# A change to a kernel

A Trainium2 kernel in raw Bass. Each change is traced through the code before it is run; then its result is given, and at the end why.

## The inputs

From the reference program:

~~~python
D_MODEL = 1024
BATCH = 1
SEQ = 512
DEPTH = 1
DEC_BATCH = 8
DEC_SEQ = 4
PAST_LEN = 4096
PAGE_SIZE = 128
N_HEADS_M = 4
HEAD_DIM_M = 256
D_MLSTM = N_HEADS_M * HEAD_DIM_M
MLSTM_CHUNK = 64
POOL_WINDOWS = (2, 4, 8, 16)
N_POOL_GROUPS = 4
POOL_GROUP_DIM = 128
D_POOL = N_POOL_GROUPS * POOL_GROUP_DIM
POOL_BUF = 15
N_EXPERTS = 16
N_EXPERT_GROUPS = 4
EXPERTS_PER_GROUP = N_EXPERTS // N_EXPERT_GROUPS
TOP_K = 2
D_EXPERT = 512
N_IN = 4 * D_MLSTM + 2 * N_HEADS_M + D_POOL + 2 * D_MODEL
ALPHA = (2 * DEPTH) ** 0.25
BETA = (8 * DEPTH) ** -0.25
LN_EPS = 1e-5
kernel_name = "xlstm_pool_moe_hybrid_step"
_drawn_inputs = setup_inputs
def setup_inputs(seed: int = 0) -> dict:
    key = jax.random.key(seed)
    ks = jax.random.split(key, 24)
    nrm = jax.random.normal
    H, dh = N_HEADS_M, HEAD_DIM_M
    forget_bias = jnp.linspace(3.0, 6.0, H)[None, :] + 0.1 * nrm(ks[7], (DEPTH, H))
    input_bias = 0.1 * nrm(ks[8], (DEPTH, H))
    return {
        "x_prompt": nrm(ks[0], (BATCH, SEQ, D_MODEL), jnp.float32),
        "x_sample": nrm(ks[1], (DEC_BATCH, DEC_SEQ, D_MODEL), jnp.float32),
        "state_C": nrm(ks[2], (DEPTH, DEC_BATCH, H, dh, dh), jnp.float32) * dh ** -0.5,
        "state_n": 0.5 * nrm(ks[3], (DEPTH, DEC_BATCH, H, dh), jnp.float32),
        "state_m": 0.5 * nrm(ks[4], (DEPTH, DEC_BATCH, H), jnp.float32),
        "state_pool": nrm(ks[5], (DEPTH, DEC_BATCH, POOL_BUF, D_POOL), jnp.float32),
        "w_in": nrm(ks[6], (DEPTH, D_MODEL, N_IN), jnp.float32) * D_MODEL ** -0.5,
        "b_gate": jnp.concatenate([input_bias, forget_bias], axis=-1).astype(jnp.float32),
        "hn_gain": 1.0 + 0.02 * nrm(ks[9], (DEPTH, H, dh), jnp.float32),
        "w_pool": nrm(ks[10], (DEPTH, N_POOL_GROUPS, POOL_GROUP_DIM, POOL_GROUP_DIM), jnp.float32) * POOL_GROUP_DIM ** -0.5,
        "pool_scale": 1.0 + 0.1 * nrm(ks[11], (DEPTH, D_POOL), jnp.float32),
        "w_proj_a": nrm(ks[12], (DEPTH, D_MLSTM, D_MODEL), jnp.float32) * D_MLSTM ** -0.5,
        "w_proj_b": nrm(ks[13], (DEPTH, D_POOL, D_MODEL), jnp.float32) * D_POOL ** -0.5,
        "w_out": nrm(ks[14], (DEPTH, D_MODEL, D_MODEL), jnp.float32) * (BETA * D_MODEL ** -0.5),
        "ln1_g": 1.0 + 0.02 * nrm(ks[15], (DEPTH, D_MODEL), jnp.float32),
        "ln1_b": 0.02 * nrm(ks[16], (DEPTH, D_MODEL), jnp.float32),
        "ln2_g": 1.0 + 0.02 * nrm(ks[17], (DEPTH, D_MODEL), jnp.float32),
        "ln2_b": 0.02 * nrm(ks[18], (DEPTH, D_MODEL), jnp.float32),
        "w_router": nrm(ks[19], (D_MODEL, N_EXPERTS), jnp.float32) * D_MODEL ** -0.5,
        "b_router": 0.01 * nrm(ks[20], (N_EXPERTS,), jnp.float32),
        "w_e_gate": nrm(ks[21], (DEPTH, N_EXPERTS, D_MODEL, D_EXPERT), jnp.float32) * D_MODEL ** -0.5,
        "w_e_up": nrm(ks[22], (DEPTH, N_EXPERTS, D_MODEL, D_EXPERT), jnp.float32) * D_MODEL ** -0.5,
        "w_e_down": nrm(ks[23], (DEPTH, N_EXPERTS, D_EXPERT, D_MODEL), jnp.float32) * (BETA * D_EXPERT ** -0.5),
    }
def setup_inputs(seed=0):
    import zlib
    import numpy as np
    out = dict(_drawn_inputs(seed))
    spreads = {}
    factors = {}
    for name, (base, spread) in spreads.items():
        noise = np.random.default_rng([zlib.crc32(name.encode()), seed]).standard_normal(out[name].shape)
        drawn = base * np.exp(spread * noise) if base else spread * noise
        out[name] = __import__('jax').numpy.asarray(drawn.astype(out[name].dtype))
    for name, factor in factors.items():
        out[name] = (out[name] * factor).astype(out[name].dtype)
    return out
~~~

## The kernel

This version passes the check below. Parts that the changes do not touch are left out, as marked.

~~~python
from contextlib import ExitStack
import concourse.bass as bass
from concourse import mybir
ALU = mybir.AluOpType
ACT = mybir.ActivationFunctionType
F32 = mybir.dt.float32
F32R = mybir.dt.float32r
BF16 = mybir.dt.bfloat16
I32 = mybir.dt.int32
U32 = mybir.dt.uint32
AX = mybir.AxisListType
P = 128
DM = 1024
SEQ, DB, DT = 512, 8, 4
NS = DB * DT
N = SEQ + NS
PT = SEQ // P
NT = PT + 1
HALF = N // 2
H, DH = 4, 256
NG, GD, BUF = 4, 128, 15
NE, EG, DE = 16, 4, 512
KT = DM // P
VW = DH + 2
ALPHA = 2.0 ** 0.25
# ... lines 26 to 29 left out
ROWS = [P] * PT + [NS]
# ... lines 31 to 43 left out
def _wide_order():
# ... lines 45 to 59 left out
    order += [("XT", NT - 1)]
    return {unit: i for i, unit in enumerate(order)}
Z = _wide_order()
J_WO = Z["WO", 0]
T_COL, T_SIL, T_N, T_HEAD, T_POOL, T_PREV, T_POUT, T_NOUT, T_LOGIT, T_POS = (
# ... lines 65 to 71 stand in the diff
        self.sem, self.base, self.count, self.per, self.turn = sem, 0, 0, 0, 0
    def value(self):
        return self.turn * self.per + (self.base + self.count) if self.per else self.base + self.count
    def mark(self, ins):
        ins.then_inc(self.sem, 1)
# ... lines 77 to 80 left out
    def end(self, turns):
        assert self.count == self.per, (self.count, self.per)
        self.base, self.count, self.per, self.turn = self.base + self.per * turns, 0, 0, 0
def build(nc, consts, x_prompt, x_sample, state_C, state_n, state_m, state_pool, w_in, b_gate, hn_gain, w_pool,
          pool_scale, w_proj_a, w_proj_b, w_out, ln1_g, ln1_b, ln2_g, ln2_b, w_router, b_router, w_e_gate, w_e_up,
          w_e_down, y_prompt, y_sample, C_prompt, n_prompt, m_prompt, pool_prompt, C_sample, n_sample, m_sample,
          pool_sample):
    ctx = ExitStack()
    sems = {}
    def sem(name):
# ... lines 91 to 96 stand in the diff
    cursor = [at0]
    WIDTH = {F32: 4, F32R: 4, BF16: 2, I32: 4, U32: 4}
    def place(name, shape, dt, offset):
        return nc.alloc_sbuf_tensor_at(name, shape, dt, offset=offset)
# ... lines 101 to 105 left out
    def keep(name, shape, dt=F32):
        t = place(name, shape, dt, cursor[0])
        cursor[0] += size(shape, dt)
        return t
# ... lines 110 to 113 left out
    def lay(start, end, *items):
        out = []
        for name, shape, dt in items:
            out.append(place(name, shape, dt, start))
            start += size(shape, dt)
        assert start <= end, (items[-1][0], start - end)
        return out
# ... lines 121 to 130 left out
    seq4 = keep("seq4", [P, 2])
    rep4 = keep("rep4", [H, 3, P])
    wm = keep("wm", [P, H, 2])
    gain = keep("gain", [P, KT])
    pscale = keep("pscale", [P, NG])
# ... lines 136 to 143 stand in the diff
    den = keep("den", [P, 2, NT])
    hst = keep("hst", [P, NT, 6])
    hmv = keep("hmv", [P, NT, 2])
    hve = keep("hve", [P, NT])
    hrs = keep("hrs", [P, NT])
# ... lines 149 to 159 left out
    XW = KT * N + 96
    r_xt = region(2 * XW * 4)
    r_ht = region(KT * N * 4)
    r1 = region(73088)
    end = cursor[0]
    assert end <= limit, (end - limit)
    r_moe = r1 + 31744
    XT_END, HT_END = r_xt + 2 * XW * 4, r1
    x_hi, x_lo = lay(r_xt, XT_END, ("x_hi", [P, XW], F32R), ("x_lo", [P, XW], F32R))
    (ht,) = lay(r_ht, HT_END, ("ht", [P, KT, N], F32))
    (xn,) = lay(r1, end, ("xn", [P, NT, DM], F32))
    li, lf, bcum, g_r, m_r, mt, nm, em = lay(r_ht, HT_END, *[(f"row_{n}", [H, N], F32) for n in
                                             ("li", "lf", "b", "g", "m", "mt", "nm", "em")])
    w_r = lf
# ... lines 174 to 182 stand in the diff
    r_sg = r1 + 13568 + size([P, NT, VW])
    sg0, sg1, sg2, sg3, wp, spn = lay(
        r_sg, r_moe, ("sg0", [P, N], F32), ("sg1", [P, N], F32), ("sg2", [P, N], F32), ("sg3", [P, N], F32),
        ("wp", [P, NG, GD], F32), ("spn", [DB * BUF, NG * GD], F32))
    sga, sgb = lay(r_moe, end, ("sga", [P, N], F32), ("sgb", [P, N], F32))
# ... lines 188 to 201 left out
    x1, lng, lnb = lay(r_xt, XT_END, ("x1", [P, NT, DM], F32), ("lng", [P, DM], F32), ("lnb", [P, DM], F32))
# ... lines 203 to 211 left out
    rsm, rk, before_b, ones_b, gates_ab, dest_f, dx, cnt_v, ovf, incl, obase, zero16, idx_f, ovx, tok_bf, dest_i, idx_i, idx_c, ctl = lay(
# ... lines 213 to 218 left out
    xg0, xg1, xgh0, xgh1, xgl0, xgl1, gs, hs, ys0, ys1, oh2 = lay(
        r_moe, end, ("xg0", [P, DM], F32), ("xg1", [P, DM], F32), ("xgh0", [P, KT, P], F32R),
        ("xgh1", [P, KT, P], F32R), ("xgl0", [P, KT, P], F32R), ("xgl1", [P, KT, P], F32R), ("gs", [P, DE], F32),
        ("hs", [P, DE], F32), ("ys0", [P, DM], F32), ("ys1", [P, DM], F32), ("oh2", [P, 2, NT, P], BF16))
    lg, pr, tmp_r, sel, gate, pos = lay(
# ... lines 224 to 229 stand in the diff
    def expert_slot(n):
        s = n % EXPERT_SLOTS
        return (split_hi[:, s, :], split_lo[:, s, :]) if s < SPLIT_SLOTS else (last_hi[:], last_lo[:])
    ya_rows = place("ya_rows", [P, PT, DM], F32, at_hi)
    ya_last = place("ya_last", [P, DM], F32, at_lo)
# ... lines 235 to 237 left out
    psum = ctx.enter_context(nc.psum_tensor("psum", [P, 8, 512], F32))
# ... lines 239 to 244 left out
    def narrow(j):
        return psum[:, 4 + j % 2, :]
    def halves(j):
        return wide(j)[:, :, 0:HALF]
    id_in, cst_in, par_in, gate_in, wg_in, nn_in, spn_in, wp_in, x1in, ln_in, wr_in = (
        sem(n) for n in (
            "id_in", "cst_in", "par_in", "gate_in", "wg_in", "nn_in", "spn_in", "wp_in", "x1in", "ln_in", "wr_in"))
# ... lines 252 to 257 stand in the diff
    z_done, t_done, h_done = sem("z_done"), sem("t_done"), sem("h_done")
    z_free = [sem("z_free0"), sem("z_free1")]
    t_free = [sem("t_free0"), sem("t_free1")]
    h_free = [sem(f"h_free{i}") for i in range(4)]
    x_done, x_lo_ok = sem("x_done"), sem("x_lo_ok")
    x_hi_ok, wgh_ok, wgl_ok, wgz_ok = (sem(n) for n in ("x_hi_ok", "wgh_ok", "wgl_ok", "wgz_ok"))
    dve, act, pool = sem("dve_step"), sem("act_step"), sem("pool_step")
# ... lines 265 to 273 stand in the diff
                         "gl_ok", ))
    mt2_ok, mix_ok, mxh_ok, mxl_ok = (
        sem(n) for n in ("mt2_ok", "mix_ok", "mxh_ok", "mxl_ok"))
    lv_ok, lr_ok, x1_out, x1_ok = (sem(n) for n in ("lv_ok", "lr_ok", "x1_out", "x1_ok"))
    sh_ok, se_ok, sel_ok, slot_ok, oh_ok, ix_done, idx_ok, xa_ok, bf_ok = (
        sem(n) for n in ("sh_ok", "se_ok", "sel_ok", "slot_ok", "oh_ok", "ix_done", "idx_ok", "xa_ok", "bf_ok"))
    xt_done, xgh_ok, xgl_ok, w_used, sig_ok, hs_ok, hi_done, hth_ok, htl_ok, ya_ok, yd_ok, y_out = (
        sem(n) for n in ("xt_done", "xgh_ok", "xgl_ok", "w_used", "sig_ok", "hs_ok", "hi_done", "hth_ok",
                         "htl_ok", "ya_ok", "yd_ok", "y_out"))
    g_in = [sem("g_in0"), sem("g_in1")]
    ys_out = [sem("ys_out0"), sem("ys_out1")]
    oh2_ok, ix2_done, ix2_ok, held_ok = (sem(n) for n in ("oh2_ok", "ix2_done", "ix2_ok", "held_ok"))
    y15_out, last_out = sem("y15_out"), sem("last_out")
    ya_in = [sem(f"ya_in{i}") for i in range(NT)]
    yb_in = [sem(f"yb_in{i}") for i in range(NT)]
    xal_ok, dve_tail = sem("xal_ok"), sem("dve_tail")
    dg_ok, xa2_ok, pc_ok, pf_ok = (sem(n) for n in ("dg_ok", "xa2_ok", "pc_ok", "pf_ok"))
    v2_ok, r2_ok, n2_ok, bias_out = (sem(n) for n in ("v2_ok", "r2_ok", "n2_ok", "bias_out"))
# ... lines 292 to 294 left out
    def z_evacuated(eng, j):
        eng.wait_ge(z_free[j % 2], j // 2 + 1)
    def t_room(eng, j):
        if j >= 2:
            eng.wait_ge(t_free[j % 2], j // 2)
# ... lines 300 to 311 stand in the diff
    def h_evac(eng, h, n):
        eng.wait_ge(state_free(n), states_before(h, n) + 1)
# ... lines 314 to 330 left out
    def dense_split_hi(eng, c):
        eng.wait_ge(raw_in[c % RAW_SLOTS], 16 * (c // RAW_SLOTS + 1))
        if c >= SPLIT_SLOTS:
            eng.wait_ge(z_done, chunk_end(c - SPLIT_SLOTS) + 1)
        nc.scalar.copy(split_hi[:, c % SPLIT_SLOTS, :], raw[:, c % RAW_SLOTS, :]).then_inc(w_hi, 1)
# ... lines 336 to 356 left out
    whole = lambda c: slice(c * P, (c + 1) * P)
# ... lines 358 to 360 left out
    def _(sp):
        def load_chunk(c, src, k=KT):
# ... lines 363 to 365 left out
            dst = raw[:, s, :].rearrange("p (k n) -> p k n", k=k)
            sp.dma_start(dst, src).then_inc(raw_in[s], 16)
        def win(col_, n=256):
            return w_in[0][:, col_:col_ + n].rearrange("(k p) n -> p k n", p=P)
        def load_state(h):
# ... lines 371 to 379 stand in the diff
                sp.dma_start(C_sample[0][:, h, dt * P:(dt + 1) * P, :].rearrange("b p e -> p b e"),
                             cb[:, :, dt, 0:DH]).then_inc(c_out, 16)
# ... lines 382 to 393 left out
        def dense_chunk(c):
            if c < C_O:
                src = win((c % 3) * DM + (c // 3) * DH)
            elif c < C_U:
                src = win(3 * DM + 256 * (c - C_O))
            elif c < C_O3:
                src = win(u0 + 256 * (c - C_U))
            else:
                src = (win(3 * DM + 768), win(g0), win(g0 + DM))[c - C_O3]
# ... lines 403 to 405 left out
        for h in range(H):
            dense_chunk(3 * h + 8)
            if h == 0:
                with nc.allow_non_contiguous_dma(reason="one number for each head and sequence"):
# ... lines 410 to 416 stand in the diff
                store_sample_state(h)
# ... lines 418 to 424 left out
        sp.wait_ge(t_done, T_HEAD + 4 * T_PER_HEAD - 1)
# ... lines 426 to 429 left out
        w_a = w_proj_a[0].rearrange("(k p) n -> p k n", p=P)
# ... lines 431 to 439 stand in the diff
        load_chunk(C_PB + 1, w_b[:, :, 512:1024], k=4)
# ... lines 441 to 449 left out
        sp.wait_ge(z_done, J_WO)
        sp.wait_ge(y_out, 32)
        sp.wait_ge(y15_out, 16)
        for i in range(PT):
            sp.dma_start(x1[:, i, :], x_prompt[0, i * P:(i + 1) * P, :]).then_inc(x1in, 16)
        sp.dma_start(x1[0:NS, PT, :], x_sample.rearrange("b t d -> (b t) d")).then_inc(x1in, 16)
        sp.dma_start(lng[:], ln1_g[0].partition_broadcast(P)).then_inc(ln_in, 16)
        sp.dma_start(lnb[:], ln1_b[0].partition_broadcast(P)).then_inc(ln_in, 16)
        def expert_chunk(slot, n_wait, wt, e, half):
            if n_wait is not None:
                sp.wait_ge(w_lo, n_wait)
            if wt is w_e_down:
                dst = raw2[:, slot, :].rearrange("p (k n) -> p k n", k=2)
                src = wt[0][bass.ds(e, 1)].rearrange("o (p k) n -> p (o k) n", p=P)[:, 2 * half:2 * half + 2, :]
            else:
                dst = raw2[:, slot, :].rearrange("p (k n) -> p k n", k=4)
                src = wt[0][bass.ds(e, 1)].rearrange("o (p k) n -> p (o k) n", p=P)[:, 4 * half:4 * half + 4, :]
            sp.dma_start(dst, src).then_inc(raw2_in[slot], 16)
# ... lines 468 to 471 left out
        for n in range(2):
# ... lines 473 to 484 stand in the diff
                                            (w_e_gate, 0), (w_e_gate, 1))):
# ... lines 486 to 507 left out
        sp.wait_ge(n_out, 64)
# ... lines 509 to 512 left out
    def _(pl):
# ... lines 514 to 516 left out
        with nc.allow_non_contiguous_dma(reason="eight gate columns and small parameters"):
# ... lines 518 to 531 left out
        pl.dma_start(y_slots[(NE - 1) * P:NE * P, :], x_hi[:, 0:DM].bitcast(F32)).then_inc(y15_out, 16)
        for h in range(H):
            pl.wait_ge(var_ok, h + 1)
            nc.gpsimd.tensor_tensor(hrs[:], hve[:], minus_half, ALU.pow).then_inc(rstd_ok, 1)
# ... lines 536 to 554 left out
            pl.dma_start(y_slots[e * P:(e + 1) * P, :], ys[e % 2][:]).then_inc(ys_out[e % 2], 16)
# ... lines 556 to 561 stand in the diff
        pl.wait_ge(y_out, 32)
# ... lines 563 to 600 left out
        for i in range(NT):
# ... lines 602 to 606 left out
            dst = y_prompt[0, i * P:(i + 1) * P, :] if i < PT else y_sample.rearrange("b t d -> (b t) d")
            pl.dma_start(dst, x1[0:r, i, :], accum_op=ALU.add).then_inc(outs, 16)
    @block.scalar
    def _(ac):
# ... lines 611 to 613 left out
        for i in range(NT):
            r = ROWS[i]
            ac.wait_ge(x_done, i + 1)
            src = startup(i).rearrange("p b (q t) -> p (b q) t", q=4)[:, :, 0:r]
# ... lines 618 to 660 left out
        for q, row in enumerate((g_r, em, w_r)):
# ... lines 662 to 669 left out
        for h in range(H):
            j = Z["B", h]
            ac.wait_ge(z_done, j + 1)
            nc.scalar.copy(two(bm[:, h, :]), halves(j)).then_inc(z_free[j % 2], 1)
        dense_split_hi(ac, 5)
        def decay(h):
            ac.wait_ge(diag_ok, h + 1)
# ... lines 677 to 683 left out
            nc.scalar.activation(ps_[:], ps_[:], ACT.Exp).then_inc(e_ok, 1)
        def heads_out(h):
            for c in range(2):
                j = Z["S", h, c]
                ac.wait_ge(z_done, j + 1)
                dst, scale = ht[:, 2 * h + c, :], ch[h % 2][:, 15 + c:16 + c]
                nc.scalar.activation(dst[:, 0:SEQ], wide(j)[:, 0, :], ACT.Copy, scale=scale)
# ... lines 691 to 702 stand in the diff
            if ct >= 2:
                ac.wait_ge(gl_ok, ct - 1)
            nc.scalar.activation(two(s[:]), halves(j), ACT.Sigmoid).then_inc(z_free[j % 2], 1)
        def gate_high(ct):
            ac.wait_ge(hg_ok, ct + 1)
            nc.scalar.copy(gh[:, ct, :], o_gate[ct][:]).then_inc(gh_ok, 1)
        for h in range(H - 1):
            decay(h)
            ac.wait_ge(t_done, T_HEAD + T_PER_HEAD * h + 7)
            ac.wait_ge(qm_ok, h + 1)
# ... lines 713 to 719 stand in the diff
            sample_values(h + 1)
# ... lines 721 to 726 left out
        ac.wait_ge(t_done, T_HEAD + T_PER_HEAD * h + 7)
        ac.wait_ge(qm_ok, h + 1)
        gate_sig(1)
# ... lines 730 to 736 stand in the diff
        gate_high(3)
        dense_split_hi(ac, C_U + 1)
        gate_sig(4)
        gate_sig(5)
        gate_high(4)
        gate_high(5)
        dense_split_hi(ac, C_O3)
        ac.wait_ge(gl_ok, 6)
        for g in range(NG):
            j = Z["U", g]
            ac.wait_ge(z_done, j + 1)
            nc.scalar.copy(ext[:, g, BUF:BUF + HALF], wide(j)[:, 0, 0:HALF])
# ... lines 749 to 761 left out
        def mix_sig(t, q):
            j = Z["M", t, q]
            ac.wait_ge(z_done, j + 1)
# ... lines 765 to 806 left out
        def expert_hi(n, used_sem, used, in_more=0, slot=None):
# ... lines 808 to 810 left out
            nc.scalar.copy(hi, raw2[:, n % MOE_SLOTS, :]).then_inc(w_hi, 1)
        def evac_x1t(i):
            r, j = ROWS[i], Z["XT", i]
            ac.wait_ge(z_done, j + 1)
            src = wide(j).rearrange("p b (q t) -> p (b q) t", q=4)[:, :, 0:r]
            nc.scalar.copy(x1t[i % 2][:, :, 0:r], src).then_inc(z_free[j % 2], 1)
# ... lines 817 to 819 left out
        for n in range(2):
            expert_hi(n, z_done, Z["T", NT - 1] + 1)
# ... lines 822 to 824 left out
        expert_hi(2, z_done, Z["T", NT - 1] + 1)
# ... lines 826 to 834 stand in the diff
            nc.scalar.copy(hth[:], psum[:, 6, :].rearrange("p (q t) -> p q t", q=4)).then_inc(hth_ok, 1)
        def gate_sigmoid():
            nc.scalar.activation(gs[:], psum[:, 2, :], ACT.Sigmoid).then_inc(sig_ok, 1)
        def store_half(e):
# ... lines 839 to 844 stand in the diff
        ac.wait_ge(xt_done, 2)
# ... lines 846 to 851 left out
        def turn(e, odd, last=False, y_used=None):
# ... lines 853 to 863 left out
                    expert_hi(n0 - 2 + j, w_used, 6 * e + (j - 1), more)
# ... lines 865 to 870 stand in the diff
        turn(1, True)
        turn(2, False)
        with ac.Fori(1, NE // 2 - 1) as t:
            turn(2 * t + 1, True, y_used=(ys_out[0], 16 * t))
# ... lines 875 to 905 left out
    def _(ve_):
# ... lines 907 to 917 left out
        for i in range(NT):
            r = ROWS[i]
            ve_.wait_ge(x_hi_ok, i + 1)
            dst = lambda t: t[:, 0:KT * N].rearrange("p (k t) -> p k t", k=KT)[:, :, i * P:i * P + r]
            src = startup(i).rearrange("p b (q t) -> p (b q) t", q=4)[:, :, 0:r]
# ... lines 923 to 969 left out
        ve_.wait_ge(t_done, T_COL + 1)
        cols = narrow(T_COL)[:, 0:3 * NT * H].rearrange("p (q i h) -> p q i h", q=3, i=NT)
        v.tensor_copy(col[:], cols).then_inc(t_free[T_COL % 2], 1)
        ve_.wait_ge(t_done, T_SIL + 1)
        v.tensor_copy(sb40[:].rearrange("p h n -> p (h n)"), narrow(T_SIL)[:, 0:H * (NS + DB)]
                      ).then_inc(t_free[T_SIL % 2], 1)
        ve_.wait_ge(t_done, T_N + 1)
        v.tensor_copy(ntr[:].rearrange("p c b h -> p (c b h)"), narrow(T_N)[:, 0:2 * NS]).then_inc(t_free[T_N % 2], 1)
# ... lines 978 to 990 left out
        dense_split_lo(ve_, 4)
# ... lines 992 to 997 stand in the diff
        def gate_mult(ct):
            z_evacuated(ve_, Z["O", ct])
            z_evacuated(ve_, Z["S", ct // 2, ct % 2])
# ... lines 1001 to 1005 left out
        def decay_start(h):
# ... lines 1007 to 1013 left out
            for i in range(PT):
                v.scalar_tensor_tensor(pb[:, PB_AT[i]:PB_AT[i] + P], bm[:, h, i * P:i * P + P], c[:, i:i + 1],
                                       const("causal"), ALU.add, ALU.add)
            v.scalar_tensor_tensor(ps_[:], bm[0:NS, h, SEQ:N], c[0:NS, PT:PT + 1], const("causal_s", NS),
                                   ALU.add, ALU.add).then_inc(diag_ok, 1)
# ... lines 1019 to 1024 stand in the diff
                                       None, ALU.mult)
            last.then_inc(t_free[j % 2], 1)
        def sample_queries(h):
            if h:
                ve_.wait_ge(c_upd, h)
            v.tensor_copy(cb[:, :, :, DH:DH + 1].rearrange("p b c o -> p b (c o)"),
                          ntr[:, :, :, h].rearrange("p c b -> p b c")).then_inc(n_ok, 1)
# ... lines 1032 to 1035 left out
            last.then_inc(qm_ok, 1)
        def sample_keys(h):
            j = T_HEAD + T_PER_HEAD * h + 2
            ve_.wait_ge(t_done, j + 1)
            v.tensor_tensor(kwm[:], bc(narrow(j)[:, 0:DH], 1, [P, 2, DH]), bc(wm[:, h, :], 2, [P, 2, DH]), ALU.mult)
            ve_.wait_ge(e_ok, h + 1)
            v.tensor_tensor(ps_[:], narrow(j)[0:NS, DH:DH + NS], ps_[:], ALU.mult).then_inc(t_free[j % 2], 1)
        def scores(h, i):
            j = T_HEAD + T_PER_HEAD * h + 3 + i
            w = SEQ - i * P
            ve_.wait_ge(t_done, j + 1)
            d = pb[:, PB_AT[i]:PB_AT[i] + w]
            v.tensor_tensor(d, narrow(j)[:, 0:w], d, ALU.mult).then_inc(t_free[j % 2], 1)
        def normalised(h, i):
            j, r = T_HEAD + T_PER_HEAD * h + 7 + i, P
            ve_.wait_ge(t_done, j + 1)
# ... lines 1052 to 1055 left out
            v.tensor_scalar(hh[0:r, i, :], narrow(j)[0:r, 0:DH], den[0:r, 1, i:i + 1], None, ALU.mult
                            ).then_inc(t_free[j % 2], 1)
# ... lines 1058 to 1066 stand in the diff
            v.tensor_scalar(hve[:], hmv[:, :, 1:2].rearrange("p i o -> p (i o)"), EPS, None, ALU.add
# ... lines 1068 to 1074 stand in the diff
        def norm(h):
            ve_.wait_ge(rstd_ok, h + 1)
            for i in range(NT):
                last = v.tensor_scalar(hh[:, i, :], hh[:, i, :], hmv[:, i, 0:1], hrs[:, i:i + 1], ALU.subtract, ALU.mult)
# ... lines 1079 to 1085 stand in the diff
            decay_start(h)
            if h == 0:
                dense_split_lo(ve_, 5)
            keys(h, 0)
# ... lines 1090 to 1114 left out
            if last_head:
                gate_mult(3)
# ... lines 1117 to 1130 stand in the diff
                gate_mult(5)
                gate_low(4)
# ... lines 1133 to 1137 left out
        ve_.wait_ge(t_done, T_POOL + 1)
# ... lines 1139 to 1142 left out
        last.then_inc(t_free[T_POOL % 2], 1)
        t_evacuated(ve_, T_POOL)
        z_evacuated(ve_, Z["U", 2])
        z_evacuated(ve_, Z["U", 3])
        v.tensor_copy(po[:, :, 0:BUF], ext[:, :, SEQ:SEQ + BUF])
        for g in range(NG):
# ... lines 1149 to 1155 stand in the diff
        v.tensor_copy(pool_p[:], narrow(T_PREV)[0:BUF, :]).then_inc(t_free[T_PREV % 2], 1)
        ve_.wait_ge(t_done, T_POUT + 1)
        v.tensor_copy(pool_s[:], narrow(T_POUT)[0:DB * BUF, :]).then_inc(t_free[T_POUT % 2], 1)
        step(v.tensor_tensor(sbb[:, :, 3:EXT], sa[:, 1:4, 3:EXT], sa[:, 1:4, 1:EXT - 2], ALU.add))
# ... lines 1160 to 1166 stand in the diff
        gate_low(7)
        dense_split_lo(ve_, C_GA0 + 1)
# ... lines 1169 to 1219 left out
        v.tensor_copy(before_b[:], const("before"))
# ... lines 1221 to 1291 left out
        ve_.wait_ge(t_done, T_POS + 1)
# ... lines 1293 to 1295 left out
        def slots_of(g):
# ... lines 1297 to 1299 left out
                                       bc(tmp_r[:, i, e0:e1], 2, [P, e1 - e0, P]), ALU.is_equal)
            last.then_inc(oh_ok, 1)
        slots_of(0)
        v.tensor_copy(pos[:], places)
        def rows_of(g):
            e0, e1 = OH_FIRST[g], OH_FIRST[g + 1]
            ve_.wait_ge(ix_done, g + 1)
            step(v.tensor_copy(idx_f[:, 2 * e0:2 * e1], psum[:, 7, 2 * e0:2 * e1]))
            pair = idx_f[:, 2 * e0:2 * e1].rearrange("p (e q) -> p e q", q=2)
            v.scalar_tensor_tensor(idx_i[:, e0:e1].unsqueeze(2), pair[:, :, 1:2], float(P), pair[:, :, 0:1], ALU.mult,
                                   ALU.add).then_inc(idx_ok, 1)
        rows_of(0)
        slots_of(1)
        v.tensor_copy(cnt_v[:], narrow(T_POS)[:, NT * NE:(NT + 1) * NE])
        step(v.tensor_tensor(gate[:], pr[:], sel[:], ALU.mult))
        step(v.tensor_reduce(rsm[:, 0, 0:NT], gate[:], AX.X, ALU.add))
        step(v.tensor_scalar(rsm[:, 0, 0:NT], rsm[:, 0, 0:NT], 1e-37, None, ALU.max))
        step(v.reciprocal(rsm[:, 4, 0:NT], rsm[:, 0, 0:NT]))
# ... lines 1318 to 1382 left out
        def turn(e, odd, last=False, y_used=None):
# ... lines 1384 to 1394 left out
                    silu(e)
# ... lines 1396 to 1401 stand in the diff
        turn(1, True)
# ... lines 1403 to 1405 left out
        turn(3, True, y_used=(ys_out[0], 16))
        rows_of(3)
        slots_of(4)
        turn(4, False, y_used=(ys_out[1], 16))
        turn(5, True, y_used=(ys_out[0], 32))
        rows_of(4)
        slots_of(5)
        turn(6, False, y_used=(ys_out[1], 32))
        choice_gates()
        turn(7, True, y_used=(ys_out[0], 48))
        rows_of(5)
        turn(8, False, y_used=(ys_out[1], 48))
# ... lines 1418 to 1487 left out
    def _(pe):
        mm = nc.tensor.matmul
        ident = const("ident")
# ... lines 1491 to 1549 left out
        for q, row in enumerate((g_r, em, w_r)):
            for i in range(NT):
                at = (q * NT + i) * H
                src = row[:, i * P:i * P + P] if i < PT else rep4[:, q, :]
# ... lines 1554 to 1573 left out
        def heads_in(h):
            pe.wait_ge(hn_ok, h + 1)
            for c in range(2):
# ... lines 1577 to 1581 left out
                last.then_inc(z_done, 1)
        def keys_in(h, q):
# ... lines 1584 to 1595 left out
            last.then_inc(t_done, 1)
        def scores_in(h, i):
            j = T_HEAD + T_PER_HEAD * h + 3 + i
            t_room(pe, j)
            for c in range(2):
# ... lines 1601 to 1614 stand in the diff
            t_evacuated(pe, T_HEAD + T_PER_HEAD * h + 3 + t)
            for i in range(t + 1):
                at = PB_AT[i] + (t - i) * P
                last = mm(narrow(j)[:, 0:VW], pb[:, at:at + P], ve[:, i, :], start=i == 0, stop=i == t)
            last.then_inc(t_done, 1)
        def sample_rows_out(h):
# ... lines 1621 to 1623 left out
            pe.wait_ge(n_ok, h + 1)
            pe.wait_ge(qm_ok, h + 1)
# ... lines 1626 to 1633 left out
            last.then_inc(t_done, 1)
        def sample_state_in(h, u):
            b, c = u // 2, u % 2
            if u == 0:
# ... lines 1638 to 1644 stand in the diff
                   ).then_inc(h_done, 1)
# ... lines 1646 to 1651 left out
        for h in range(H):
# ... lines 1653 to 1665 left out
            scores_in(h, 1)
# ... lines 1667 to 1673 stand in the diff
            beside(h, 2, 1)
# ... lines 1675 to 1696 left out
        last.then_inc(t_done, 1)
        project(*gate_unit(6), x_hi, x_lo)
        pe.wait_ge(po_ok, 1)
        for j, a, n in ((T_PREV, 0, BUF), (T_POUT, BUF, rows)):
            t_room(pe, j)
            for g in range(NG):
                last = nc.tensor.transpose(narrow(j)[0:n, whole(g)], po[:, g, a:a + n], ident)
# ... lines 1704 to 1710 stand in the diff
        def pooled(g):
# ... lines 1712 to 1716 left out
            last.then_inc(z_done, 1)
# ... lines 1718 to 1769 left out
        def x1_columns(i):
# ... lines 1771 to 1776 left out
            last.then_inc(z_done, 1)
# ... lines 1778 to 1794 left out
            x1_columns(i - 1)
# ... lines 1796 to 1801 stand in the diff
        out = narrow(T_POS)
        chosen = selb[:].rearrange("p i e -> p (i e)")
        mm(out[:, 0:NE], before_b[:], chosen[:, 0:NE], start=True, stop=True)
        for k in range(1, NT + 1):
            mm(out[:, k * NE:(NT + 1) * NE], ones_b[:], chosen[:, 0:(NT + 1 - k) * NE], start=k == 1, stop=False)
        mm(out[:, NE:NT * NE], before_b[:], chosen[:, NE:NT * NE], start=False, stop=True).then_inc(t_done, 1)
        def rows_of(g):
            pe.wait_ge(oh_ok, g + 1)
            for e in range(OH_FIRST[g], OH_FIRST[g + 1]):
                for i in range(NT):
# ... lines 1812 to 1819 stand in the diff
            for k in range(KT):
                last = nc.tensor.transpose(out[:, k, :], cols[:, k, :], ident)
# ... lines 1822 to 1849 left out
        def hidden_in():
            cols = hs[:].rearrange("t (p k) -> t k p", k=4)
            for k in range(4):
# ... lines 1853 to 1858 stand in the diff
            pe.wait_ge(w_lo, C_MOE + n + 1)
# ... lines 1860 to 1868 left out
        def turn(e, odd, n0, next_rows, first=False):
# ... lines 1870 to 1999 left out
~~~

## The check

Each version is built for the chip and then run in the instruction-level simulator with its race detector on. The run must end, and the outputs must be finite and agree with the reference within bounds. A version can fail by a data race, a semaphore race, a deadlock, NaN or inf, wrong values, a read of memory that it has not written, or a refusal by the build. The simulator fills memory that was never written with NaN and refuses most reads of bytes that still belong to an earlier tile.

## Change 1, to the kernel above

~~~diff
--- before.py
+++ after.py
@@ -65,7 +65,9 @@
     0, 1, 2, 3, 51, 52, 53, 54, 55, 56)
 T_PER_HEAD = 12
 OH_FIRST = (0, 1, 4, 7, 10, 13, NE)
-H_PER_HEAD = 18
+H_PER_HEAD = 16
+KVW = PT * (DH + VW)
+PS_BANK = (6, 0, 1, 2, 3, 5, 6, 7)
 S_ROWS = NS // 4
 class Steps:
     def __init__(self, sem):
@@ -91,6 +93,7 @@
         sems[name] = ctx.enter_context(nc.semaphore(name))
         return sems[name]
     x1_rows = nc.dram_tensor("x1_rows", [N, DM], F32).ap()
+    kv_rows = nc.dram_tensor("kv_rows", [H, P, KVW], F32).ap()
     y_slots = nc.dram_tensor("y_slots", [(NE + XTRA) * P, DM], F32).ap()
     at0 = (nc.sbuf_base + 63) // 64 * 64
     limit = nc.sbuf_usable_end
@@ -136,8 +139,8 @@
     nn = keep("nn", [NS, DH])
     ntr = keep("ntr", [P, 2, DB, H])
     ch = [keep("ch0", [P, 32]), keep("ch1", [P, 32])]
-    ncols = keep("ncols", [P, 72])
-    nrows = keep("nrows", [72, P])
+    ncols = keep("ncols", [P, 64])
+    nrows = keep("nrows", [64, P])
     held = keep("held", [1, 1])
     warm = keep("warm", [1, 1])
     rsx = keep("rsx", [P, 1])
@@ -174,9 +177,8 @@
     qt, kt, kw = lay(r1, r1 + 13568, ("qt", [P, 2, N], F32), ("kt", [P, 2, SEQ + P], F32), ("kw", [P, PT, DH], F32))
     ve, kwm, pb, ps_ = lay(r1 + 13568, r_moe, ("ve", [P, NT, VW], F32), ("kwm", [P, 2, DH], F32),
                            ("pb", [P, 1280], F32), ("ps_", [NS, NS], F32))
-    bm, smk, qm, cp, cb, hh = lay(r_moe, end, ("bm", [P, H, N], F32), ("smk", [P, H, DB, NS], F32),
-                                  ("qm", [P, 2, DB, NS], F32), ("cp", [P, 2, VW], F32),
-                                  ("cb", [P, DB, 2, VW], F32), ("hh", [P, NT, DH], F32))
+    bm, smk, qm, cb, hh = lay(r_moe, end, ("bm", [P, H, N], F32), ("smk", [P, H, DB, NS], F32),
+                                  ("qm", [P, 2, DB, NS], F32), ("cb", [P, DB, 2, VW], F32), ("hh", [P, NT, DH], F32))
     wg_hi, wg_lo = lay(r1 + NT * DM * 4, end, ("wg_hi", [P, KT, P], F32R), ("wg_lo", [P, KT, P], F32R))
     gh = place("gh", [P, KT, N], F32R, r1)
     (gl,) = lay(r_ht, HT_END, ("gl", [P, KT, N], F32R))
@@ -224,6 +226,9 @@
         r_moe + 9 * DM * 4 + 2 * NT * P * 2, end,
         *[(n, [P, NT, NE], F32) for n in ("lg", "pr", "tmp_r", "sel", "gate", "pos")])
     dest = lg
+    *kv, cpa = lay(r_moe, r_moe + 9 * DM * 4 + 2 * NT * P * 2, *[(f"kv{h}", [P, KVW], F32) for h in range(H)],
+                   ("cpa", [P, 6, VW], F32))
+    cpb = place("cpb", [P, 2, VW], F32, r_xt + NT * DM * 4 + DM * 4)
     xg, xgh, xgl, ys = (xg0, xg1), (xgh0, xgh1), (xgl0, xgl1), (ys0, ys1)
     last_hi = place("last_hi", [P, CHUNK], F32R, at_raw)
     last_lo = place("last_lo", [P, CHUNK], F32R, at_raw + CHUNK * 4)
@@ -252,6 +257,7 @@
     x_in = [sem(f"x_in{i}") for i in range(NT)]
     raw_in = [sem(f"raw_in{i}") for i in range(RAW_SLOTS)]
     raw2_in = [sem(f"raw2_in{i}") for i in range(MOE_SLOTS)]
+    kv_out, kv_in, ps_done, ps_ok = (sem(n) for n in ("kv_out", "kv_in", "ps_done", "ps_ok"))
     c_in, c_out, cp_out, outs, m_out, n_out, pool_out = (
         sem(n) for n in ("c_in", "c_out", "cp_out", "outs", "m_out", "n_out", "pool_out"))
     w_hi, w_lo = sem("w_hi"), sem("w_lo")
@@ -265,9 +271,8 @@
     gate_m, gate_l, row_ok, em_ok, rows_dve = (
         sem(n) for n in ("gate_m", "gate_l", "row_ok", "em_ok", "rows_dve"))
     ready = sem("ready")
-    diag_ok, e_ok, n_ok, qm_ok, var_ok, rstd_ok, hn_ok, c_upd, cp_ok, = (
-        sem(n) for n in ("diag_ok", "e_ok", "n_ok", "qm_ok", "var_ok", "rstd_ok", "hn_ok", "c_upd", "cp_ok",
-                         ))
+    diag_ok, e_ok, n_ok, qm_ok, var_ok, rstd_ok, hn_ok, c_upd = (
+        sem(n) for n in ("diag_ok", "e_ok", "n_ok", "qm_ok", "var_ok", "rstd_ok", "hn_ok", "c_upd"))
     sv_ok = sem("sv_ok")
     pt_ok, po_ok, pbh_ok, hg_ok, gh_ok, gl_ok, = (
         sem(n) for n in ("pt_ok", "po_ok", "pbh_ok", "hg_ok", "gh_ok",
@@ -300,12 +305,13 @@
     def t_evacuated(eng, j):
         eng.wait_ge(t_free[j % 2], j // 2 + 1)
     def state_bank(n):
-        return (6, 7, 4, 5)[n if n < 2 else (n - 2) % 4]
+        return (6, 7, 4, 5)[n % 4]
     def states_before(h, n):
-        q = n if n < 2 else (n - 2) % 4
-        return (5 * h + (0 if n < 2 else 1 + (n - 2) // 4)) if q < 2 else 4 * h + (n - 2) // 4
+        return 4 * h + n // 4
     def state_free(n):
-        return h_free[n if n < 2 else (n - 2) % 4]
+        return h_free[n % 4]
+    def prompt_state(g):
+        return psum[:, PS_BANK[g], 128:128 + VW], cpa[:, g, :] if g < 6 else cpb[:, g - 6, :]
     def h_room(eng, h, n):
         if states_before(h, n):
             eng.wait_ge(state_free(n), states_before(h, n))
@@ -371,9 +377,26 @@
             for dt in range(2):
                 src = state_C[0][:, h, dt * P:(dt + 1) * P, :].rearrange("b p e -> p b e")
                 sp.dma_start(cb[:, :, dt, 0:DH], src).then_inc(c_in, 16)
-        def store_prompt_state(h):
-            sp.wait_ge(cp_ok, h + 1)
-            sp.dma_start(C_prompt[0, 0, h].rearrange("(t p) e -> p t e", p=P), cp[:, :, 0:DH]).then_inc(cp_out, 16)
+        def store_keys_values(h):
+            t_evacuated(sp, T_HEAD + T_PER_HEAD * h)
+            t_evacuated(sp, T_HEAD + T_PER_HEAD * h + 1)
+            sp.dma_start(kv_rows[h, :, 0:PT * DH], kw[:].rearrange("p i d -> p (i d)")).then_inc(kv_out, 16)
+            z_evacuated(sp, Z["V", h])
+            sp.dma_start(kv_rows[h, :, PT * DH:KVW], ve[:, 0:PT, :].rearrange("p i e -> p (i e)")).then_inc(kv_out, 16)
+        def load_keys_values():
+            sp.wait_ge(z_done, Z["T", NT - 1] + 1)
+            sp.wait_ge(kv_out, 32 * H)
+            for h in range(H):
+                sp.dma_start(kv[h][:], kv_rows[h]).then_inc(kv_in, 16)
+        def store_prompt_states():
+            for h in range(H):
+                sp.wait_ge(ps_ok, 2 * h + 2)
+                src = cpa[:, 2 * h:2 * h + 2, :] if h < 3 else cpb[:]
+                sp.dma_start(C_prompt[0, 0, h].rearrange("(t p) e -> p t e", p=P), src[:, :, 0:DH]).then_inc(cp_out, 16)
+            with nc.allow_non_contiguous_dma(reason="one number for each row of a state"):
+                dst = n_prompt[0, 0].rearrange("h (t p) -> p (h t)", p=P)
+                sp.dma_start(dst[:, 0:6].unsqueeze(2), cpa[:, :, DH:DH + 1]).then_inc(n_out, 16)
+                sp.dma_start(dst[:, 6:8].unsqueeze(2), cpb[:, :, DH:DH + 1]).then_inc(n_out, 16)
         def store_sample_state(h):
             sp.wait_ge(c_upd, h + 1)
             for dt in range(2):
@@ -410,7 +433,7 @@
                     sp.wait_ge(rows_dve, 1)
                     sp.dma_start(m_prompt[0].rearrange("o h -> h o"), mout[:, DB:DB + 1]).then_inc(m_out, 16)
                     sp.dma_start(m_sample[0].rearrange("b h -> h b"), mout[:, 0:DB]).then_inc(m_out, 16)
-            store_prompt_state(h)
+            store_keys_values(h)
             dense_chunk(3 * h + 9)
             dense_chunk(3 * h + 10)
             if h < H - 1:
@@ -431,9 +454,8 @@
         load_chunk(C_PB, w_b[:, :, 0:512], k=4)
         t_evacuated(sp, T_NOUT)
         for dt in range(2):
-            sp.dma_start(n_prompt[0, 0][:, dt * P:(dt + 1) * P], nrows[4 * dt:4 * dt + 4, :]).then_inc(n_out, 16)
             sp.dma_start(n_sample[0][:, :, dt * P:(dt + 1) * P].rearrange("b h d -> (b h) d"),
-                         nrows[8 + 32 * dt:40 + 32 * dt, :]).then_inc(n_out, 16)
+                         nrows[32 * dt:32 + 32 * dt, :]).then_inc(n_out, 16)
         t_evacuated(sp, T_POUT)
         sp.dma_start(pool_prompt[0, 0], pool_p[:]).then_inc(pool_out, 16)
         sp.dma_start(pool_sample[0].rearrange("b j c -> (b j) c"), pool_s[:]).then_inc(pool_out, 16)
@@ -473,12 +495,15 @@
             expert_chunk(4 + n, None, w_e_gate, 1, n)
         def store_rows():
             for i in range(NT):
+                if i == 3:
+                    load_keys_values()
                 sp.wait_ge(x1_ok, i + 1)
                 r = ROWS[i]
                 sp.dma_start(x1_rows[i * P:i * P + r, :], x1[0:r, i, :]).then_inc(x1_out, 16)
         store_rows()
         sp.wait_ge(x1_out, 16 * NT)
         sp.dma_start(lng[:], ln2_g[0].partition_broadcast(P)).then_inc(ln_in, 16)
+        store_prompt_states()
         sp.wait_ge(g_in[0], 16)
         with sp.Fori(1, NE - 1) as e:
             for j, (wt, half) in enumerate(((w_e_up, 0), (w_e_up, 1), (w_e_down, 0), (w_e_down, 1),
@@ -556,6 +581,7 @@
         pl.wait_ge(y15_out, 16)
         pl.wait_ge(idx_ok, 1)
         pl.wait_ge(x1_out, 16 * NT)
+        pl.wait_ge(ps_done, 2)
         gather(0)
         pl.wait_ge(idx_ok, 2)
         gather(1)
@@ -691,12 +717,6 @@
                 mine = wide(j)[:, 1, 0:4 * (NS + S_ROWS)].rearrange("p (g n) -> p g n", g=4)[:, :, 0:S_ROWS]
                 nc.scalar.activation(dst[:, SEQ:N].rearrange("p (g n) -> p g n", g=4), mine, ACT.Copy, scale=scale
                                      ).then_inc(z_free[j % 2], 1)
-        def prompt_state(h):
-            if h:
-                ac.wait_ge(cp_out, 16 * h)
-            for dt in range(2):
-                ac.wait_ge(h_done, H_PER_HEAD * h + dt + 1)
-                nc.scalar.copy(cp[:, dt, :], psum[:, state_bank(dt), 0:VW]).then_inc(state_free(dt), 1)
         def gate_sig(ct):
             j, s = Z["O", ct], o_gate[ct]
             ac.wait_ge(z_done, j + 1)
@@ -713,7 +733,6 @@
             query(h + 1, 0)
             query(h + 1, 1)
             dense_split_hi(ac, 3 * h + 6)
-            prompt_state(h)
             key(h + 1, 0)
             key(h + 1, 1)
             dense_split_hi(ac, 3 * h + 7)
@@ -730,7 +749,6 @@
         gate_high(0)
         gate_high(1)
         dense_split_hi(ac, C_U)
-        prompt_state(h)
         gate_sig(2)
         gate_high(2)
         gate_sig(3)
@@ -826,9 +844,10 @@
         expert_hi(3, z_done, Z["T", NT - 1] + 1)
         nc.scalar.activation(warm[:], const("ones", 1)[:, 0:1], ACT.Sigmoid)
         ac.wait_ge(x1_out, 16 * NT)
-        for i in range(NT):
-            r = ROWS[i]
-            nc.scalar.mul(x1[0:r, i, :], x1[0:r, i, :], ALPHA).then_inc(xal_ok, 1)
+        for g in range(2 * H):
+            src, dst = prompt_state(g)
+            ac.wait_ge(ps_done, g + 1)
+            nc.scalar.copy(dst, src).then_inc(ps_ok, 1)
         def split_x(e):
             nc.scalar.copy(xgh[e % 2][:], wide(0).rearrange("p b (q t) -> p (b q) t", q=4)).then_inc(xgh_ok, 1)
         def split_h():
@@ -839,6 +858,9 @@
             nc.scalar.copy(ys[e % 2][:, 0:512], psum[:, 4, :]).then_inc(ya_ok, 1)
         ac.wait_ge(xt_done, 1)
         split_x(0)
+        for i in range(NT):
+            r = ROWS[i]
+            nc.scalar.mul(x1[0:r, i, :], x1[0:r, i, :], ALPHA).then_inc(xal_ok, 1)
         expert_hi(4, w_used, 1)
         ac.wait_ge(w_used, 2)
         gate_sigmoid()
@@ -865,6 +887,9 @@
             ac.wait_ge(w_used, 6 * e + 4)
             if y_used is not None:
                 ac.wait_ge(*y_used)
+            if y_used is None:
+                ac.wait_ge(cp_out, 16 * H)
+                ac.wait_ge(n_out, 64)
             store_half(0 if odd else 1)
             ac.wait_ge(hi_done, e + 1)
             split_h()
@@ -992,6 +1017,8 @@
         def values(h):
             j = Z["V", h]
             ve_.wait_ge(z_done, j + 1)
+            if h:
+                ve_.wait_ge(kv_out, 32 * h)
             v.tensor_copy(ve[:, 0:PT, 0:DH], wide(j).rearrange("p b (q n) -> p (b q) n", q=2)
                           ).then_inc(z_free[j % 2], 1)
         values(0)
@@ -1019,6 +1046,8 @@
         def keys(h, q):
             j = T_HEAD + T_PER_HEAD * h + q
             ve_.wait_ge(t_done, j + 1)
+            if h:
+                ve_.wait_ge(kv_out, 32 * h)
             for k in range(2):
                 i = 2 * q + k
                 last = v.tensor_scalar(kw[:, i, :], narrow(j)[:, k * DH:(k + 1) * DH], ch[h % 2][:, 10 + i:11 + i],
@@ -1058,9 +1087,6 @@
             t_evacuated(ve_, j)
             step(v.bn_stats(hst[0:r, i, :], hh[0:r, i, :]))
         def variance(h):
-            h_evac(ve_, h, 1)
-            v.tensor_copy(ncols[:, 0:8].rearrange("p (c h) -> p c h", c=2)[:, :, h:h + 1], cp[:, :, DH:DH + 1]
-                          ).then_inc(cp_ok, 1)
             for i in range(NT):
                 last = v.bn_aggr(hmv[:, i, :], hst[:, i, :])
             step(last)
@@ -1068,7 +1094,7 @@
                             ).then_inc(var_ok, 1)
         def states(h, first, end_):
             for n in range(first, end_):
-                b, c = 2 * ((n - 2) % 4) + (n - 2) // 8, (n - 2) // 4 % 2
+                b, c = 2 * (n % 4) + n // 8, n // 4 % 2
                 ve_.wait_ge(h_done, H_PER_HEAD * h + n + 1)
                 v.scalar_tensor_tensor(cb[:, b, c, :], cb[:, b, c, :], ch[h % 2][:, 17 + b:18 + b],
                                        psum[:, state_bank(n), 0:VW], ALU.mult, ALU.add).then_inc(state_free(n), 1)
@@ -1079,7 +1105,7 @@
             last.then_inc(hn_ok, 1)
         def states_end(h):
             h_evac(ve_, h, H_PER_HEAD - 1)
-            v.tensor_copy(ncols[:, 8:72].rearrange("p (c b h) -> p b c h", c=2, b=DB)[:, :, :, h:h + 1],
+            v.tensor_copy(ncols[:, 0:64].rearrange("p (c b h) -> p b c h", c=2, b=DB)[:, :, :, h:h + 1],
                           cb[:, :, :, DH:DH + 1]).then_inc(c_upd, 1)
         for h in range(H):
             last_head = h == H - 1
@@ -1117,14 +1143,14 @@
                 gate_low(3)
             normalised(h, 4)
             variance(h)
-            states(h, 2, 6)
+            states(h, 0, 4)
             norm(h)
-            states(h, 6, 10)
+            states(h, 4, 8)
             dense_split_lo(ve_, C_U + 1 if last_head else 3 * h + 7)
-            states(h, 10, 14)
+            states(h, 8, 12)
             if not last_head:
                 values(h + 1)
-            states(h, 14, H_PER_HEAD)
+            states(h, 12, H_PER_HEAD)
             states_end(h)
             if last_head:
                 gate_mult(4)
@@ -1149,7 +1175,6 @@
             last = v.tensor_copy(po[:, g, BUF:].rearrange("p (b t) -> p b t", b=DB), seqs(ext, g)[:, :, DT:DT + BUF])
         last.then_inc(po_ok, 1)
         ve_.wait_ge(c_out, 32 * H)
-        ve_.wait_ge(cp_out, 16 * H)
         ve_.wait_ge(z_done, Z["S", H - 1, 1] + 1)
         step(v.tensor_tensor(sa[:, :, 1:EXT], ext[:, :, 1:EXT], ext[:, :, 0:EXT - 1], ALU.add))
         ve_.wait_ge(t_done, T_PREV + 1)
@@ -1160,7 +1185,7 @@
         step(v.tensor_tensor(sa[:, 2:4, 7:EXT], sbb[:, 1:3, 7:EXT], sbb[:, 1:3, 3:EXT - 4], ALU.add))
         step(v.tensor_tensor(sbb[:, 2, 15:EXT], sa[:, 3, 15:EXT], sa[:, 3, 7:EXT - 8], ALU.add))
         ve_.wait_ge(t_done, T_NOUT + 1)
-        v.tensor_copy(nrows[:], narrow(T_NOUT)[0:72, 0:P]).then_inc(t_free[T_NOUT % 2], 1)
+        v.tensor_copy(nrows[:], narrow(T_NOUT)[0:64, 0:P]).then_inc(t_free[T_NOUT % 2], 1)
         gate_mult(6)
         gate_mult(7)
         gate_low(6)
@@ -1396,6 +1421,9 @@
             ve_.wait_ge(w_used, 6 * e + 4)
             if y_used is not None:
                 ve_.wait_ge(*y_used)
+            if y_used is None:
+                ve_.wait_ge(cp_out, 16 * H)
+                ve_.wait_ge(n_out, 64)
             store_half(0 if odd else 1)
             ve_.wait_ge(hth_ok, e + 1)
             h_low()
@@ -1601,14 +1629,6 @@
                 last = mm(narrow(j)[:, 0:SEQ - i * P], kt[:, c, i * P:i * P + P], qt[:, c, i * P:SEQ], start=c == 0,
                           stop=c == 1)
             last.then_inc(t_done, 1)
-        def prompt_state_in(h):
-            z_evacuated(pe, Z["V", h])
-            t_evacuated(pe, T_HEAD + T_PER_HEAD * h + 1)
-            for c in range(2):
-                h_room(pe, h, c)
-                for i in range(PT):
-                    last = mm(psum[:, state_bank(c), 0:VW], kw[:, i, whole(c)], ve[:, i, :], start=i == 0, stop=i == PT - 1)
-                last.then_inc(h_done, 1)
         def rows_out(h, t):
             j = T_HEAD + T_PER_HEAD * h + 7 + t
             t_room(pe, j)
@@ -1638,7 +1658,7 @@
                 t_evacuated(pe, T_HEAD + T_PER_HEAD * h + 10)
                 t_evacuated(pe, T_HEAD + T_PER_HEAD * h + 11)
             for g in range(4):
-                n = 2 + 4 * u + g
+                n = 4 * u + g
                 h_room(pe, h, n)
                 rows = slice(g * NS, (g + 1) * NS)
                 mm(psum[:, state_bank(n), 0:VW], kwm[rows, b, whole(c)], ve[rows, PT, :], start=True, stop=True
@@ -1667,7 +1687,6 @@
             scores_in(h, 2)
             beside(h, 1, 1)
             scores_in(h, 3)
-            prompt_state_in(h)
             rows_out(h, 0)
             beside(h, 2, 0)
             rows_out(h, 1)
@@ -1704,7 +1723,7 @@
             last.then_inc(t_done, 1)
         t_room(pe, T_NOUT)
         pe.wait_ge(c_upd, H)
-        nc.tensor.transpose(narrow(T_NOUT)[0:72, 0:P], ncols[:], ident).then_inc(t_done, 1)
+        nc.tensor.transpose(narrow(T_NOUT)[0:64, 0:P], ncols[:], ident).then_inc(t_done, 1)
         project(*gate_unit(7), x_hi, x_lo)
         def gate_of_mix(q):
             project(Z["M", 0, q], C_GA0 + q // 2, (q % 2) * P, x_hi, x_lo)
@@ -1796,6 +1815,24 @@
         logits_in(NT - 2)
         x1_columns(NT - 1)
         logits_in(NT - 1).then_inc(t_done, 1)
+        def prompt_states(first, end_):
+            for n in range(first, end_):
+                g, i = divmod(n, PT)
+                h, c = divmod(g, 2)
+                if n % (2 * PT) == 0:
+                    pe.wait_ge(kv_in, 16 * (h + 1))
+                if n == 5 * PT:
+                    t_evacuated(pe, T_LOGIT)
+                if n == 6 * PT:
+                    pe.wait_ge(ps_ok, 1)
+                keys = kv[h][:, i * DH + c * P:i * DH + c * P + P]
+                values = kv[h][:, PT * DH + i * VW:PT * DH + (i + 1) * VW]
+                last = mm(prompt_state(g)[0], keys, values, start=i == 0, stop=i == PT - 1)
+                if i == PT - 1:
+                    last.then_inc(ps_done, 1)
+        z_evacuated(pe, Z["XT", NT - 2])
+        z_evacuated(pe, Z["XT", NT - 1])
+        prompt_states(0, 12)
         pe.wait_ge(bf_ok, 1)
         pe.wait_ge(sel_ok, 1)
         t_room(pe, T_POS)
@@ -1812,8 +1849,11 @@
                     last = mm(psum[:, 7, 2 * e:2 * e + 2], onehot[:, i, e - OH_FIRST[g], :], tok_bf[:, 2 * i:2 * i + 2],
                               start=i == 0, stop=i == NT - 1)
             last.then_inc(ix_done, 1)
+        prompt_states(12, 16)
         rows_of(0)
+        prompt_states(16, 23)
         rows_of(1)
+        prompt_states(23, 4 * 2 * H)
         def rows_in(e):
             out = wide(0).rearrange("p b (q t) -> p (b q) t", q=4)
             cols = xg[e % 2][:].rearrange("t (p k) -> t k p", k=KT)
@@ -1853,6 +1893,7 @@
                 last = nc.tensor.transpose(psum[:, 6, k * P:(k + 1) * P], cols[:, k, :], ident)
             last.then_inc(hi_done, 1)
         pe.wait_ge(g_in[0], 16)
+        pe.wait_ge(ps_ok, 3)
         rows_in(0)
         pe.wait_ge(xgh_ok, 1)
         for n in range(4):
~~~

### Trace

1. Hunks in order.
- Constants: `H_PER_HEAD` 18 to 16; new `KVW` = 4*(256+258) = 2056; new `PS_BANK`.
- New DRAM tensor `kv_rows`.
- `ncols` and `nrows` go from 72 to 64. `cp` leaves the layout, so `cb` and `hh` move down 2080 bytes.
- `kv0..3` and `cpa` are laid from `r_moe`; `cpb` is placed in the `r_xt` region.
- Semaphores `kv_out`, `kv_in`, `ps_done`, `ps_ok` arrive; `cp_ok` goes.
- State banks are renumbered; `prompt_state(g)` names banks and destinations.
- SP: key/value stores per head, reload at `i == 3`, late state stores; the `n_prompt` stores move.
- Pool: `ps_done >= 2` before `gather(0)`.
- ACT: per-head copies removed, eight late copies added, alpha scaling moved after `split_x(0)`, waits before `store_half`.
- DVE: `kv_out` waits in `values` and `keys`; ranges shift; one `cp_out` wait removed.
- PE: `prompt_state_in` removed; `prompt_states` runs in pieces around `rows_of`; `ps_ok >= 3` before `rows_in(0)`.

2. State numbering. With n = 0..15, `state_bank` gives 6, 7, 4, 5 and repeats. `states_before(1, 0)` = 4, the four increments head 0 makes on `h_free[0]`. `states_before(h, 15)+1` = 4h+4, right for `states_end`. DVE decodes b = 2*(n%4)+n//8 and c = n//4%2. PE uses u = n//4, giving c = u%2 and b = u//2 over row group g, the same mapping. DVE slices 0:4, 4:8, 8:12, 12:16 cover it. Counts agree.

3. `ncols` and `nrows`. The sample block is 2*8*4 = 64 columns. The transpose yields rows 0:64, and the stores take 0:32 and 32:64. `n_out` still totals four DMAs = 64, and the final wait of 64 agrees.

4. Space. Each kv takes 8224 bytes, four take 32896, and `cpa` takes 6*258*4 = 6192: 39088. The end is 9*4096+2560 = 39424, so it fits with 336 bytes spare. `cpb` starts 24576 bytes into `r_xt`, where `lnb` starts, and takes 2064. It lies inside the region.

5. Do later tiles overwrite kv too soon? `xg0` and `xg1` cover bytes 0..8192, inside `kv0` (0..8224). Pool waits `ps_done >= 2`, so head 0 has been consumed. `xgh0` from 8192 is written by `split_x(0)`, after all eight `ps_done` waits on ACT. `ys1` overlays `cpa` from 32896, and both writers wait `cp_out` 64 and `n_out` 64 first. Those uses close.

6. `cpb` over `lnb`: ACT waits `x1_out` 16*NT before copying, so the rows that used the ln1 bias are finished. Any later load of the ln2 bias is in left-out lines; not judged.

7. PSUM width: columns 128:386 fit one 512-column bank. Banks by g: 6, 0, 1, 2, 3, 5, 6, 7. Banks 0 to 3 are the likely wide halves, and the two XT evacuations are awaited. Bank 5 holds T_LOGIT = 55, awaited at n = 20. Bank 6 is reused at g = 6 after `ps_ok >= 1`, which is the copy of g = 0. Each is ordered.

8. Bank 7. `rows_of` writes columns 2e:2e+2 there, and g = 7 (n = 28..31) writes 128:386 there after PE's `rows_of(1)`. DVE reads bank 7 in its `rows_of(1)` after `ix_done >= 2`. Does PE wait for that read before n = 28? Inside `prompt_states(23, 32)` the waits are `kv_in` at n = 24 and `ps_ok >= 1` at n = 24, the latter an ACT copy. Neither follows DVE's read. For group 0 the order came from `oh_ok >= 2`, since `slots_of(1)` follows `rows_of(0)` on DVE; group 1 has no counterpart before g = 7. DVE's `rows_of(1)` read and PE's g = 7 writes are unordered in one bank and all its quadrants. The Trainium skill (PSUM) says two engines on one bank and quadrant collide even at disjoint columns. The suspicion stands as a possible bank conflict.

9. The kw and ve stores. `store_keys_values(h)` issues two DMAs after evacuation. Head 0 raises `kv_out` to 32, and `keys(1, 0)` waits 32 before overwriting `kw`. A middle trip, head 2, waits 64. `values(3)` waits 96. The semaphore is waited only at full batches, and the next batch cannot be issued earlier because `keys` gates it. Between heads it is clean.

10. Head 3. Its stores take `kv_out` from 96 to 128. Who overwrites `kw` and `ve` afterwards? `gh = place("gh", [P, KT, N], F32R, r1)`. From r1, `qt` takes 4352 bytes, `kt` 5120 (to 9472), `kw` 4096 (to 13568), `ve` 5160 (to 18728). One `gh` slice is 544*4 = 2176. Slice 4 is 8704..10880, which covers `kw` from 9472. Slice 5 is inside `kw`; slice 6 (13056..15232) and slice 7 (to 17408) reach `ve`.

11. Does `gate_high(4)` wait for the stores? It waits `hg_ok >= 5`, from DVE's `gate_mult(4)` after `states_end(3)`. DVE's highest `kv_out` wait by then is 96. `kv_out` is a new name, so every wait on it is in the diff: `values`, `keys`, and `load_keys_values` with `32 * H`. The last is on SP, much later, behind `z_done` of T. Before the change, the last reader of `kw` was PE, whose `h_done` the consumers waited for; now the reader is a DMA. ACT does wait on `raw_in` for chunks SP issued later, but issue order is not completion. The Trainium skill (DMA bandwidth and descriptors) says a later k = 1 DMA's semaphore says nothing about an earlier k = 16 one's other 15 engines. So the DMA read of head 3's `kw` is unordered with ACT's write of `gh[:, 4, :]`.

12. Removed waits. `cp_out` on DVE before `sa` guarded `cp`, which no longer exists; `c_out` 32*H for `cb` stays. `cp_ok` has no waiter left.

13. Deadlock: could SP at `i == 3` stall the rows? It waits for the last T unit, which PE issues before the last two XT units, and `kv_out` 128, which needs nothing more. ACT's copies need `ps_done`, which PE produces; g = 6 needs `ps_ok` 1, produced after g = 0 and `x1_out`. Both SP and PE reach those. The moved alpha scaling needs `xt_done` 1; readers of `xal_ok` are left out. No printed cycle appears.

14. Weighing. The unprotected overwrite of head 3's `kw` by `gh` exists on every schedule as an unordered pair and is met first in program time. The bank 7 overlap comes later. Both are data races. The values would probably be right if the DMA finished in time, so a failure should come from the race detector. The remaining doubt is whether the detector credits same-queue DMA order through `raw_in` and whether the bank accesses overlap in time.

Verdict before the run: it fails with a data race (chance of passing: 24 in 100).

### Result

The version failed with a data race.

~~~text
RaceCondition: Single-core race (core 0)
WRITE(gh_109) without proper synchronization with prior op READ(kw_97) that updates kv_out to 112, but this WRITE only waited on kv_out >= 96. The prior op is SDMA packets on HWDGE queue of SP (qSPDynamicHW) engines 0,1,2,3,4,5,6,7,8,9,10,11,12,13,14,15 (#52 on engine 0).
Prior Instruction I-280 :  SP DMACopy wait:S[t_free0]>=21 out=[dt.float32@kv_rows_set+789504:[[2056, 128], [1, 1024]]] in=[dt.float32@kw_97_set:[[1024, 128], [1, 1024]]] queue=qSPDynamicHW mode=Copy oob_is_err=True cce_op=AluOpType.bypass single_packet=False ant_dge_precooked=True  update:S[kv_out]+=16
Current Instruction I-1046 : ACT TensorCopy wait:S[hg_ok]>=5 out=[dt.float32r@gh_109_set+2176:[[4352, 128], [1, 544]]] in=[dt.float32@sga_117_set:[[544, 128], [1, 544]]]  update:S[gh_ok]++1
~~~

## Trying a fix

Steps 10 and 11 found it: I-280 is the `kw` store raising `kv_out` to 112, and I-1046 is `gate_high(4)`, knowing only 96. A DVE wait for 128 before `gate_mult(4)` covers slices 4 to 7. Partial `kv_in` counts, shared by four loads in flight, are mended too.

~~~diff
--- before.py
+++ after.py
@@ -1154,4 +1154,5 @@
             states_end(h)
             if last_head:
+                ve_.wait_ge(kv_out, 32 * H)
                 gate_mult(4)
                 gate_mult(5)
@@ -1821,5 +1822,5 @@
                 h, c = divmod(g, 2)
                 if n % (2 * PT) == 0:
-                    pe.wait_ge(kv_in, 16 * (h + 1))
+                    pe.wait_ge(kv_in, 16 * H)
                 if n == 5 * PT:
                     t_evacuated(pe, T_LOGIT)
~~~

The new wait reaches ACT through `hg_ok`, so every later `gh` write follows both of head 3's stores. Those stores need only earlier evacuations, so no cycle is likely. Waiting for all four loads adds no dependency they lack. The remaining risks are the bank 7 overlap of step 8, which the first message may hide, and the left-out accesses around the `kv`, `cpa` and `cpb` tiles. Passing is somewhat more likely than not. Chance of passing: 66 in 100.

The patched version failed with a data race.

~~~text
PsumBankConflict: PSUM bank conflict (core 0): DVE READ(psum) and the earlier PE WRITE(psum) both use PSUM bank 7, partitions 0-31, and nothing orders them: the earlier instruction is PE instruction #4197 and engine DVE is only synchronized with PE instructions through #4188. Two engines may not access one 2048-byte PSUM bank within the same 32-partition quadrant at the same time, reads included and whether or not their bytes overlap (here partitions 0-127 on PE and 0-127 on DVE): the bank is one single-ported RAM per partition and the hardware does not arbitrate. On trn2 the NEFF runs to completion and NRT reports TRAINIUM_NC_ERROR_TYPE_PSUM_COLLISION (NRT_EXEC_COMPLETED_WITH_ERR, code 1004), a colliding read can return corrupted data and a colliding Activation or DVE write is mostly dropped; measured for every pairing of a PE write, an Activation read or write and a DVE read or write in one block, clean across quadrants and across banks. Order the two with a semaphore wait, or put them on different banks. (neuron-cc's scheduler fences such pairs, in a pass concourse does not run; T
~~~

### A second try, on top of the first

The first fault is gone, and step 8's, which it hid, now shows. The message sets a DVE read of bank 7 against PE #4197, with DVE synchronized only through #4188. If #4188 is the last product of PE's `rows_of(1)`, that read is the `idx_f` copy behind `ix_done` 2, and `prompt_states(23, 32)` adds nine products, so #4197 is n = 31, the last of g = 7. The change's `PS_BANK` sends g = 7 to bank 7, and no wait before n = 28 covers the read. DVE signals `idx_ok` 2 after the copy, so PE must wait for that before n = 28. The message shows the read needs no PE instruction after #4188, so the wait closes no cycle. ACT's later read already holds back PE's further writes, through `xgh_ok`.

~~~diff
--- before.py
+++ after.py
@@ -1825,4 +1825,6 @@
                 if n == 5 * PT:
                     t_evacuated(pe, T_LOGIT)
+                if n == 7 * PT:
+                    pe.wait_ge(idx_ok, 2)
                 if n == 6 * PT:
                     pe.wait_ge(ps_ok, 1)
~~~

PE's write of g = 7 now follows DVE's read, and ACT's copy of g = 7 follows through `ps_done` 8, so bank 7 has one user at a time. DVE reaches `idx_ok` 2 without later PE work, so a deadlock is unlikely. What is left is a further fault behind this one: the `oh2` bytes over `cpa`, a left-out load over `cpb`, or wrong values in the late states. The printed waits seem to cover these. Chance of passing: 77 in 100.

The patched version passed the check.

The run confirms that both reported pairs are ordered; the patched version was not run on a chip. The patch cures both faults. No run tested the `kv_in` hunk alone; it gives up head 0's products beside later loads. The `kv_out` wait also holds DVE's `gate_mult(4)` and `gate_mult(5)`, which waiting on ACT before `gate_high(4)` would spare. "need only earlier evacuations" is false: the stores also follow SP's `dense_chunk(3 * h + 8)`. Where PE's next `rows_of` stands was a guess.

## Why change 1 failed

Of the values that a DMA's semaphore takes, only the full completion count shows that the DMA has finished with its bytes (the Trainium skill, DMA bandwidth and descriptors). Before the change PE was the last reader of `kw` and `ve`, and its `h_done` was awaited before the slices of `gh` over those bytes were written.

The chip has no ordering here either: before `gate_high(4)` ACT waits, in the printed lines, for no chunk issued after head 3's stores. A late read would put gate values into head 3's `kv_rows` and so into `C_prompt`. The DMA would likely finish in time; not run.

The second fault falls under the rule of the Trainium skill (PSUM): two engines may not access one bank within one quadrant at the same time, whatever columns they touch. Before the change `prompt_states` did not exist, and PE's next group in `rows_of` waited for `oh_ok`, as step 8 says of group 0. The new products in bank 7 wait for no such signal. `idx_ok` 2 supplies it, because DVE raises it after its copy out of the bank.

The trace in hindsight. Steps 10 and 11 decided the first message, and step 8 foretold the second. Step 14 was right that the `gh` pair is met first, so the first run could not show the bank 7 pair.

Step 11 has a false clause: "ACT does wait on `raw_in` for chunks SP issued later". Before `gate_high(4)` ACT gets no further than `C_U + 1`, which is likely chunk 16. SP issues chunk 17 before head 3's stores, and 18 and 19 after both of them. Step 14's doubt about `raw_in` is moot for the same reason.

The trace missed that four loads share `kv_in`: `16 * (h + 1)` can be met by mixed completions. No run reported it; the patched version waits for `16 * H`. Step 5 omits `oh2`, which `cpa` also overlays. Step 6 left the load of the ln2 bias open.

To carry over. When a buffer's last reader changes from a compute engine to a DMA, list every later tile placed over those bytes that a compute engine writes and check that its writer is ordered, directly or through another engine's wait, after the DMA's full final count, especially after the last loop trip, where no next iteration does the waiting. When new matmuls take a PSUM bank, check that every other engine's earlier read or write of that bank in the same quadrants is ordered before them, whatever its columns.
